# A change to a kernel

A Trainium2 kernel in raw Bass for eight cores. Each change is traced through the code before it is run; then its result is given, and at the end why.

## The inputs

From the reference program:

~~~python
D_MODEL = 1024
BATCH = 8
SEQ = 2048
DEPTH = 1
DEC_BATCH = 128
DEC_SEQ = 1
PAST_LEN = 16384
PAGE_SIZE = 128
MIX_WIDTH = D_MODEL
POOL_WINDOWS = (2, 4, 8, 16)
POOL_GROUPS = len(POOL_WINDOWS)
POOL_WIDTH = MIX_WIDTH // 2
POOL_GC = POOL_WIDTH // POOL_GROUPS
POOL_HIST = max(POOL_WINDOWS) - 1
CONV_WIDTH = MIX_WIDTH - POOL_WIDTH
CONV_HEADS = 8
CONV_K = 3
IN_COLS = POOL_WIDTH + 3 * CONV_WIDTH
D_FF = 2816
PLE_DIM = 256
EPS = 1e-6
kernel_name = "hybrid_pool_shortconv_convffn_step"
def setup_inputs(seed: int = 0) -> dict:
    key = jax.random.key(seed)
    ks = iter(jax.random.split(key, 32))
    f32 = jnp.float32
    nrm = lambda shape, s=1.0: (jax.random.normal(next(ks), shape, f32) * s)
    gain = lambda shape: 1.0 + 0.05 * jax.random.normal(next(ks), shape, f32)
    return {
        "x_prompt": nrm((BATCH, SEQ, D_MODEL)),
        "x_sample": nrm((DEC_BATCH, DEC_SEQ, D_MODEL)),
        "state_pool": nrm((DEPTH, DEC_BATCH, POOL_HIST, POOL_WIDTH)),
        "state_conv": nrm((DEPTH, DEC_BATCH, CONV_K - 1, CONV_WIDTH)),
        "state_ffn": nrm((DEPTH, DEC_BATCH, CONV_K - 1, 2 * D_FF)),
        "p_prompt": nrm((DEPTH, BATCH, SEQ, PLE_DIM)),
        "p_sample": nrm((DEPTH, DEC_BATCH, DEC_SEQ, PLE_DIM)),
        "g_mix": gain((DEPTH, D_MODEL)),
        "w_in": nrm((DEPTH, D_MODEL, IN_COLS), D_MODEL ** -0.5),
        "w_pool": nrm((DEPTH, POOL_GROUPS, POOL_GC, POOL_GC), POOL_GC ** -0.5),
        "pool_scale": gain((DEPTH, POOL_WIDTH)),
        "conv_w": nrm((DEPTH, CONV_K, CONV_WIDTH), CONV_K ** -0.5),
        "conv_b": nrm((DEPTH, CONV_WIDTH), 0.02),
        "w_out": nrm((DEPTH, MIX_WIDTH, D_MODEL), MIX_WIDTH ** -0.5),
        "g_ffn": gain((DEPTH, D_MODEL)),
        "w_up": nrm((DEPTH, D_MODEL, 2 * D_FF), D_MODEL ** -0.5),
        "ffn_conv_w": nrm((DEPTH, CONV_K, 2 * D_FF), CONV_K ** -0.5),
        "ffn_conv_b": nrm((DEPTH, 2 * D_FF), 0.02),
        "w_down": nrm((DEPTH, D_FF, D_MODEL), D_FF ** -0.5),
        "g_ple": gain((DEPTH, D_MODEL)),
        "w_ple_gate": nrm((DEPTH, D_MODEL, D_MODEL), D_MODEL ** -0.5),
        "w_ple_proj": nrm((DEPTH, PLE_DIM, D_MODEL), PLE_DIM ** -0.5),
        "g_final": gain((D_MODEL,)),
    }
~~~

## The kernel

This version passes the check below. Parts that the changes do not touch are left out, as marked.

~~~python
import numpy as np
from contextlib import ExitStack
import concourse.bass as bass
import concourse.mybir as mybir
from concourse.bass_utils import run_bass_kernel_spmd
F32 = mybir.dt.float32
F32R = mybir.dt.float32r
AF = mybir.ActivationFunctionType
ALU = mybir.AluOpType
NCORES = 8
NPROMPT = 2048
NS = 16
BW = 416
BN = (416, 416, 416, 408, 408)
BO = (0, 416, 832, 1248, 1656)
NBLK = 5
LASTB = 4
NPR_LAST = BN[LASTB] - NS
TILES = ((0, 1, 2), (3, 4))
SUBS = (((0, 1), (2,)), ((3, 4),))
RSLOT = (1, 2, 3, 0, 1)
GSLOT = (0, 1, 2, 0, 1)
HSLOT = (0, 1, 2, 0, 1)
HBASE = (16, 432, 848, 24, 432)
HW = 848 + BW
ROWW = 432
NSCR = 9
NW = 10
WCOL = 1024
NUNIT = 102
NRS = 5
EPS = 1e-6
GM, GF, GP, GFIN, PSC, CW, CB, FW, FB, NV = 0, 8, 16, 24, 32, 36, 48, 52, 184, 228
POOL_W = (2, 4, 8, 16)
POOL_ROWS = (1, 3, 7, 15)
POOL_OFF = (0, 1, 4, 11)
PARTS = ((0, 8), (8, 14), (14, 22))
class Prog:
    ENGS = ("pe", "act", "dve", "pool", "sp")
    STRICT = ("pool", "dve", "act")
    def __init__(self):
        self.streams = {e: [] for e in self.ENGS}
        self.count = {}
        self.waited = {e: {} for e in self.ENGS}
        self.last_write = {}
        self.readers = {}
    def _deps(self, eng, r, w):
        deps = []
        for k in r:
# ... lines 50 to 67 left out
        for s, v in best.items():
            if self.waited[eng].get(s, 0) < v:
                self.waited[eng][s] = v
                waits.append((s, v))
        return waits
    def op(self, eng, fn, r=(), w=(), sem=None, inc=1, tok_eng=None):
        waits = self._deps(eng, r, w)
        semname = sem if sem is not None else "s_" + eng
        v = self.count.get(semname, 0) + inc
        self.count[semname] = v
        tok = (semname, v, tok_eng if tok_eng is not None else eng)
        self.streams[eng].append((waits, fn, semname, inc))
        for k in r:
            self.readers.setdefault(k, []).append(tok)
        for k in w:
            self.last_write[k] = tok
            self.readers[k] = []
        return tok
    def dma(self, queue, sem, fn, r=(), w=()):
        return self.op(queue, fn, r, w, sem=sem, inc=16, tok_eng="dma:" + sem)
def build_program():
    nc = bass.Bass("TRN2", target_bir_lowering=False, dynamic_dma_scratch_size=2048)
    P = Prog()
    def din(name, shape):
        return nc.dram_tensor(name, shape, F32, kind="ExternalInput").ap()
    def dout(name, shape):
        return nc.dram_tensor(name, shape, F32, kind="ExternalOutput").ap()
# ... lines 95 to 111 left out
    with es:
        def sb(name, shape, dt=F32):
            return es.enter_context(nc.sbuf_tensor(name, shape, dt))
        R = sb("R", [128, 4, 8, BW])
        H = sb("H", [128, 8, HW], F32R)
        GB = sb("GB", [128, 8, 3 * BW], F32R)
        SCR = sb("SCR", [128, NSCR, 2, ROWW])
        WS = sb("WS", [128, NW, WCOL], F32R)
        RS = sb("RS", [128, NRS, BW])
        WP = sb("WP", [128, 4, 128], F32R)
        VEC = sb("VEC", [128, NV])
        ONES = sb("ONES", [128, 128], F32R)
        EPSV = sb("EPSV", [128, 1])
        DUMMY = sb("DUMMY", [128, 2])
        HSM = sb("HSM", [128, 8, 2])
        HSU = sb("HSU", [128, 4, 16])
        HSF = sb("HSF", [128, 8, 2])
        FBASE = sb("FBASE", [128, 44, NS])
        CBASE = sb("CBASE", [128, 4, NS])
        POOLS = sb("POOLS", [128, 4, NS])
        INVC = sb("INVC", [128, 4, 16])
        UOUT = sb("UOUT", [128, 4, 31])
        COUT = sb("COUT", [128, 4, 18])
        FOUT = sb("FOUT", [128, 44, 18])
        PS = es.enter_context(nc.psum_tensor("PS", [128, 8, 512], F32))
# ... lines 137 to 142 left out
        sems = {n: es.enter_context(nc.semaphore(n)) for n in sem_names}
        def vcol(c):
            return VEC[:, c:c + 1]
        def dve(fn, r, w):
            P.op("dve", fn, r=r, w=w)
        def act(out, in_, func, r, w, **kw):
            P.op("act", (lambda e: e.activation(out=out, in_=in_, func=func, **kw)), r=r, w=w)
        def tt(out, in0, in1, op, r, w, eng="dve"):
            P.op(eng, (lambda e: e.tensor_tensor(out=out, in0=in0, in1=in1, op=op)), r=r, w=w)
        def stt(out, in0, scalar, in1, op0, op1, r, w):
            P.op("dve", (lambda e: e.scalar_tensor_tensor(out=out, in0=in0, scalar=scalar, in1=in1,
                                                          op0=op0, op1=op1)), r=r, w=w)
        def pcopy(out, in_, r, w):
            P.op("pool", (lambda e: e.tensor_copy(out=out, in_=in_)), r=r, w=w)
        def Rb(b, k):
            return R[:, RSLOT[b], k, 0:BN[b]]
        def rkey(b, k):
            return ("R", RSLOT[b], k)
        def Rs(S, k):
            n = BN[S[0]]
            return R[:, RSLOT[S[0]]:RSLOT[S[0]] + len(S), k, 0:n]
        def Hb(b, k, halo=0):
            return H[:, k, HBASE[b] - halo:HBASE[b] + BN[b]]
        def hrk(b, k, halo=0):
            ks = [("H", k, HSLOT[b])]
            if halo:
                ks.append("Hh" if HSLOT[b] == 0 else ("H", k, HSLOT[b] - 1))
            return ks
        def Gb(b, k):
            o = GSLOT[b] * BW
            return GB[:, k, o:o + BN[b]]
        def gkey(b, k):
            return ("GB", k, GSLOT[b])
        def Gs(S, k):
            o = GSLOT[S[0]] * BW
            return GB[:, k, o:o + len(S) * BW].rearrange("p (b c) -> p b c", b=len(S))[:, :, 0:BN[S[0]]]
        def scr(i, S, a=0, z=None):
            z = BN[S[0]] if z is None else z
            return SCR[:, i, 0:len(S), 16 + a:16 + z]
        def psv(bank, S, a=0, z=None):
            z = BN[S[0]] if z is None else z
            return PS[:, bank:bank + len(S), a:z]
# ... lines 185 to 187 left out
        def banks(n):
            for i in list(cool):
                cool[i] -= n
                if cool[i] <= 0:
                    del cool[i]
            p = rr["ps"]
            for _ in range(16):
                if n == 2 and p % 2:
                    p = (p + 1) % 8
                if not any((p + i) in held or (p + i) in cool for i in range(n)):
                    rr["ps"] = (p + n) % 8
                    return p
                p = (p + 1) % 8
            raise AssertionError("banks")
        def pkeys(bank, S):
            return [("ps", bank + i) for i in range(len(S))]
        def hold_stat():
            for c in (7, 6, 5, 4):
                if c not in held:
                    held.add(c)
                    return c
            raise AssertionError("stat banks")
        kept = {"scr": set(), "rs": set()}
        def ring(what, n):
            s = rr[what]
            for _ in range(n):
                if s not in kept[what]:
                    rr[what] = (s + 1) % n
                    return s
                s = (s + 1) % n
            raise AssertionError(what)
        def next_scr():
            return ring("scr", NSCR)
        def next_rs():
            return ring("rs", NRS)
        nunits = NUNIT * len(TILES)
# ... lines 224 to 245 left out
        def take():
            i = ust["next"]
            ust["next"] += 1
            assert i < ust["issued"], "unit not issued"
            return i
        def done(i):
            ust["done"].add(i)
            issue_units()
        def wlhs(i, nk):
            v = WS[:, i % NW, 0:nk * 128].rearrange("p (k o) -> p k o", k=nk)
            return lambda k: v[:, k, :]
        def wkey(i):
            return ("w", i % NW)
        def pe_run(items, r, w):
            def fn(e):
                ins = None
                for (o, l, m, st, sp) in items:
                    ins = e.matmul(o, l, m, start=st, stop=sp)
                return ins
            P.op("pe", fn, r=r, w=w)
        def mm(bank, S, lhs, rhs, rk, nk, wk, halo=0, mid=()):
            items, keys = [], list(wk)
            for bi, b in enumerate(S):
                for k in range(nk):
                    items.append((PS[:, bank + bi, 0:BN[b] + halo], lhs(k), rhs(b, k), k == 0, k == nk - 1))
                    keys += rk(b, k)
                if bi == 0 and mid:
                    pe_run(items, keys, pkeys(bank, S))
                    run(mid)
                    items = []
            if items:
                pe_run(items, keys, pkeys(bank, S))
        def mm_kouter(outs, rhs, rk, nk, wk, halo=0, order=None, breaks=None):
            order = order or tuple(range(nk))
            for i, k in enumerate(order):
                items, keys, wkeys = [], list(wk), []
                for (bank, S, lhs) in outs:
                    for bi, b in enumerate(S):
                        items.append((PS[:, bank + bi, 0:BN[b] + halo], lhs(k), rhs(b, k), i == 0, i == nk - 1))
                        keys += rk(b, k)
                    wkeys += pkeys(bank, S)
                pe_run(items, keys, wkeys)
                if breaks:
                    run(breaks.get(i, ()))
        def run(fns):
            for f in fns:
                f()
        class Norm:
            def __init__(self, b, sq, alt=(), src=None, pairs=0, eng=None, chain=0):
                self.pairs = pairs
                self.chain = chain
                self.eng = eng
                self.src = src or (lambda k: (Rb(b, k), rkey(b, k)))
                self.b = b
                self.sq = sq
                self.alt = alt
                self.bank = hold_stat()
                self.cnt = 0
                self.done_sq = []
                self.pend = []
            def square(self, k):
                b = self.b
                ap, key = self.sq(k)
                ap = ap[:, 0:BN[b]]
                x, xk = self.src(k)
                if k in self.alt:
                    tt(ap, x, x, ALU.mult, r=[xk], w=[key])
                else:
                    act(ap, x, AF.Square, r=[xk], w=[key])
                self.done_sq.append((ap, key))
                if k < self.chain:
                    a0, k0 = self.done_sq[0]
                    if k:
                        tt(a0, a0, ap, ALU.add, r=[k0, key], w=[k0], eng=self.eng)
                    if k == self.chain - 1:
                        self.pend.append((a0, k0))
                elif k >= 2 * self.pairs:
                    self.pend.append((ap, key))
                elif k % 2 and self.eng:
                    self.pair(k // 2)
            def pair_last(self):
                if self.pairs == 4:
                    self.pair(3, "dve")
            def pair(self, m, eng=None):
                (a0, k0), (a1, k1) = self.done_sq[2 * m:2 * m + 2]
                tt(a0, a0, a1, ALU.add, r=[k0, k1], w=[k0], eng=eng or self.eng)
                self.pend.append((a0, k0))
            def total(self):
                return 8 - self.pairs - (self.chain - 1 if self.chain else 0)
            def mm(self, n=1):
                for _ in range(n):
                    if not self.pend:
                        return
                    ap, key = self.pend.pop(0)
                    st, sp = self.cnt == 0, self.cnt == self.total() - 1
                    self.cnt += 1
                    pe_run([(PS[:, self.bank, 0:BN[self.b]], ONES[:, :], ap, st, sp)],
                           [key, "ONES"], [("ps", self.bank)])
            def copy(self):
                self.close(AF.Identity, self.in_sbuf())
                self.free()
            def close(self, func, dst):
                self.mm(8)
                assert self.cnt == self.total()
                self.rs, self.rk = dst
                act(self.rs, PS[:, self.bank, 0:BN[self.b]], func, r=[("ps", self.bank), "EPSV"],
                    w=[self.rk], bias=EPSV[:, 0:1], scale=1.0 / 1024.0)
            def in_sbuf(self):
                self.slot = next_rs()
                kept["rs"].add(self.slot)
                return RS[:, self.slot, 0:BN[self.b]], ("rs", self.slot)
            def last_use(self):
                if self.rk[0] == "rs":
                    kept["rs"].discard(self.slot)
                else:
                    self.free()
            def free(self):
                held.discard(self.bank)
                cool[self.bank] = 5
            def root(self):
                act(self.rs, self.rs, AF.Exp, r=[self.rk], w=[self.rk], scale=-0.5)
            def finish(self, sbuf=False):
                self.close(AF.Ln, self.in_sbuf() if sbuf else (PS[:, self.bank, 0:BN[self.b]], ("ps", self.bank)))
                if sbuf:
                    self.free()
                self.root()
            def finish_copied(self):
                act(self.rs, self.rs, AF.Ln, r=[self.rk], w=[self.rk])
                self.root()
        def sq_H(b):
            return lambda k: (Hb(b, k), ("H", k, HSLOT[b]))
        def sq_G(slot, ks=(0, 1, 2, 3, 6, 7, 0, 1)):
            def f(k):
                return GB[:, ks[k], slot * BW:slot * BW + BW], ("GB", ks[k], slot)
            return f
        def sq_spare(k):
            q = k if k < 6 else k - 5
            kk, o = 6 + q % 2, q // 2
            return GB[:, kk, o * BW:o * BW + BW], ("GB", kk, o)
        def apply_h(nm, gcol, k):
            b = nm.b
            x, xk = nm.src(k)
            stt(Hb(b, k), x, vcol(gcol + k), nm.rs, ALU.mult, ALU.mult,
                r=[xk, nm.rk, "VEC"], w=[("H", k, HSLOT[b])])
            if k == 7:
                nm.last_use()
        def apply_y(nm, k):
            b = nm.b
            stt(Rb(b, k), Rb(b, k), vcol(GFIN + k), nm.rs, ALU.mult, ALU.mult,
                r=[rkey(b, k), nm.rk, "VEC"], w=[rkey(b, k)])
            if k == 7:
                nm.last_use()
        def y_out(b):
            P.dma("sp", "semY%d" % b, (lambda e: e.dma_start(out=yT[b], in_=R[:, RSLOT[b], :, :])),
                  r=[rkey(b, k) for k in range(8)])
        def x_in(b, sem, k0=0, k1=8, after=(), eng="sp"):
            P.dma(eng, "semX%d" % sem, (lambda e: e.dma_start(
                out=R[:, RSLOT[b], k0:k1, :], in_=xT[b, :, k0:k1, :])),
                r=after, w=[rkey(b, k) for k in range(k0, k1)])
        def ptv(b, k):
            return GB[:, 4 + k, GSLOT[b] * BW:GSLOT[b] * BW + BN[b]]
        def ptk(b):
            return [("GB", 4, GSLOT[b]), ("GB", 5, GSLOT[b])]
        def p_in(b):
            o = GSLOT[b] * BW
            P.dma("pool", "semPT%d" % b, (lambda e: e.dma_start(out=GB[:, 4:6, o:o + BW], in_=pT[b])), w=ptk(b))
        RAW = R[:, RSLOT[3], :, :].rearrange("p k c -> p (k c)")
        U2 = RAW[:, 0:4 * ROWW].rearrange("p (g c) -> p g c", g=4)
        class Row:
            def __init__(self, slot=None, g=None):
                self.slot, self.g = slot, g
                self.key = ("ur", g) if slot is None else ("scr", slot)
            def at(self, a, z, bi=0, nb=1):
                if self.slot is None:
                    return U2[:, self.g:self.g + 1, 16 + a:16 + z]
                return SCR[:, self.slot, bi:bi + nb, 16 + a:16 + z]
        def scr_rows():
            out = []
            for _ in range(4):
                i = next_scr()
                kept["scr"].add(i)
                out.append(Row(i))
            return out
        def history(bi, rows, src, src_bi, n):
            for g in range(4):
                o = rows[g].at(-16, 0, bi)
                if src is None:
                    P.op("pool", (lambda e, o=o: e.memset(o, 0.0)), w=[rows[g].key])
                elif src == "HSU":
                    pcopy(o, HSU[:, g:g + 1, :], r=["HSU"], w=[rows[g].key])
                else:
                    act(o, src[g].at(n - 16, n, src_bi), AF.Copy, r=[src[g].key], w=[rows[g].key])
        P.dma("pool", "semC", lambda e: e.dma_start(out=VEC[:, :], in_=vec_d), w=["VEC"])
        for q in range(4):
            x_in(0, q, 2 * q, 2 * q + 2)
        P.op("dve", lambda e: e.memset(ONES[:, :].bitcast(F32), 1.0), w=["ONES"])
        P.op("dve", lambda e: e.memset(EPSV[:, :], EPS), w=["EPSV"])
        act(DUMMY[:, 0:1], EPSV[:, 0:1], AF.Ln, r=["EPSV"], w=["DUMMY"])
        r01 = scr_rows()
        history(0, r01, None, 0, 0)
        gate_first[0] = [rkey(0, 0)]
        issue_units(limit=4)
        x_in(1, 4, 0, 4, after=[("w", 0)])
        x_in(1, 5, 4, 6)
        x_in(1, 8, 6, 8)
        x_in(2, 6, 0, 4)
        x_in(2, 7, 4, 8)
        P.op("pool", (lambda e: e.memset(H[:, :, 0:16].bitcast(F32), 0.0)), w=["Hh"])
        for g, wdw in enumerate(POOL_W):
            P.op("pool", (lambda e, g=g, wdw=wdw: e.memset(INVC[:, g, :], 1.0 / wdw)), w=[("INVC", g)])
            for c in range(wdw - 1):
                P.op("pool", (lambda e, g=g, c=c: e.memset(INVC[:, g, c:c + 1], 1.0 / (c + 1))),
                     w=[("INVC", g)])
        gate_first[4] = [rkey(2, 4)]
        issue_units(limit=8)
        P.dma("pool", "semWP", lambda e: e.dma_start(out=WP[:, :, :], in_=w_pool_d), w=["WP"])
        issue_units()
        raw = [rkey(3, k) for k in range(8)]
        def state_in():
            first = raw + [("ur", g) for g in range(4)]
            P.dma("sp", "semS", lambda e: e.dma_start(out=RAW[:, 0:416], in_=spn_d), w=first)
            P.dma("sp", "semS", lambda e: e.dma_start(out=RAW[:, 416:544], in_=sc_d.rearrange("p a b -> p (a b)")),
                  w=["raw2"])
            P.dma("sp", "semS", lambda e: e.dma_start(out=RAW[:, 544:1952],
                                                      in_=sf_d.rearrange("p a b -> p (a b)")), w=["raw3"])
            for kk in raw + ["raw2", "raw3"]:
                P.last_write[kk] = ("semS", P.count["semS"], "dma:semS")
            P.dma("sp", "semO", lambda e: e.dma_start(out=nfs_d, in_=sf_d[:, 1, :]))
            P.dma("sp", "semO", lambda e: e.dma_start(out=ncs_d, in_=sc_d[:, 1, :]))
            P.dma("sp", "semO", lambda e: e.dma_start(out=nps_d, in_=sp_d[:, 1:15, :]))
        def state_bases():
            def bc(c, n):
                return VEC[:, c:c + n].unsqueeze(2).to_broadcast([128, n, NS])
            s0 = RAW[:, 544:1248].rearrange("p (c s) -> p c s", s=NS)
            s1 = RAW[:, 1248:1952].rearrange("p (c s) -> p c s", s=NS)
            c0 = RAW[:, 416:480].rearrange("p (c s) -> p c s", s=NS)
            c1 = RAW[:, 480:544].rearrange("p (c s) -> p c s", s=NS)
            rr_ = ["raw2", "raw3", "VEC"] + raw
            tt(FBASE[:, :, :], s0, bc(FW, 44), ALU.mult, r=rr_, w=["FBASE"])
            tt(s1, s1, bc(FW + 44, 44), ALU.mult, r=rr_, w=["raw3"])
            tt(CBASE[:, :, :], c0, bc(CW, 4), ALU.mult, r=rr_, w=["CBASE"])
            tt(c1, c1, bc(CW + 4, 4), ALU.mult, r=rr_, w=["raw2"])
            tt(FBASE[:, :, :], FBASE[:, :, :], s1, ALU.add, r=rr_ + ["FBASE"], w=["FBASE"])
            tt(CBASE[:, :, :], CBASE[:, :, :], c1, ALU.add, r=rr_ + ["CBASE"], w=["CBASE"])
            tt(FBASE[:, :, :], FBASE[:, :, :], bc(FB, 44), ALU.add, r=["FBASE", "VEC"], w=["FBASE"])
            tt(CBASE[:, :, :], CBASE[:, :, :], bc(CB, 4), ALU.add, r=["CBASE", "VEC"], w=["CBASE"])
            for g in range(4):
                o = POOL_OFF[g] * NS
# ... lines 494 to 498 left out
        def u_groups(b, uu, bk, gs, breaks=None):
            mm_kouter([(bk[g], (b,), wlhs(uu[g], 8)) for g in gs], lambda b_, k: Hb(b_, k),
                      lambda b_, k: hrk(b_, k), 8, [wkey(uu[g]) for g in gs], breaks=breaks)
        def u_evac(b, bi, bk, rows, gs=range(4), nm=None):
            n = BN[b]
            for g in gs:
                o, i = rows[g].at(0, n, bi), PS[:, bk[g]:bk[g] + 1, 0:n]
                if nm:
                    tt(o, i, nm.rs.unsqueeze(1), ALU.mult, r=[("ps", bk[g]), nm.rk], w=[rows[g].key])
                else:
                    act(o, i, AF.Copy, r=[("ps", bk[g])], w=[rows[g].key])
        def raw_h(b, k):
            act(Hb(b, k), Rb(b, k), AF.Identity, r=[rkey(b, k), "VEC"], w=[("H", k, HSLOT[b])], scale=vcol(GM + k))
        def pool_chain(S, g, U):
            wdw = POOL_W[g]
            n = BN[S[0]]
            nb = len(S)
            st = {}
            ops = []
            def first():
                st["cur"], st["dst"] = next_scr(), next_scr()
                kept["scr"].update((st["cur"], st["dst"]))
                tt(SCR[:, st["cur"], 0:nb, 2:16 + n], U.at(-14, n, 0, nb), U.at(-15, n - 1, 0, nb), ALU.add,
                   r=[U.key], w=[("scr", st["cur"])])
            def add(sh):
                cur, dst, lo = st["cur"], st["dst"], 2 * sh
                tt(SCR[:, dst, 0:nb, lo:16 + n], SCR[:, cur, 0:nb, lo:16 + n],
                   SCR[:, cur, 0:nb, lo - sh:16 + n - sh], ALU.add, r=[("scr", cur)], w=[("scr", dst)])
                st["cur"], st["dst"] = dst, cur
            def last():
                cur, dst = st["cur"], st["dst"]
                stt(Gs(S, g), scr(cur, S), 1.0 / wdw, U.at(0, n, 0, nb), ALU.mult, ALU.subtract,
                    r=[("scr", cur), U.key], w=[gkey(b, g) for b in S])
                if S[0] == 0:
                    tt(SCR[:, dst, 0, 0:15], SCR[:, cur, 0, 16:31], INVC[:, g, 0:15], ALU.mult,
                       r=[("scr", cur), ("INVC", g)], w=[("scr", dst)])
                    tt(Gb(0, g)[:, 0:15], SCR[:, dst, 0, 0:15], U.at(0, 15)[:, 0, :], ALU.subtract,
                       r=[("scr", dst), U.key], w=[gkey(0, g)])
                if LASTB in S:
                    bi = S.index(LASTB)
                    us = U.at(NPR_LAST, n, bi)[:, 0, :]
                    pcopy(UOUT[:, g, :], U.at(NPR_LAST - 15, n, bi)[:, 0, :], r=[U.key], w=["UOUT"])
                    tt(SCR[:, dst, 0, 0:NS], us, POOLS[:, g, :], ALU.add,
                       r=[U.key, ("POOLS", g)], w=[("scr", dst)])
                    stt(Gb(LASTB, g)[:, NPR_LAST:n], SCR[:, dst, 0, 0:NS], 1.0 / wdw, us, ALU.mult, ALU.subtract,
                        r=[("scr", dst), U.key], w=[gkey(LASTB, g)])
                kept["scr"].difference_update((cur, dst))
                if U.slot is not None:
                    kept["scr"].discard(U.slot)
            ops.append(first)
            for i in range(g):
                ops.append(lambda sh=2 << i: add(sh))
            ops.append(last)
            return ops
        def pool_mm(S, g):
            bk = banks(len(S))
            mm(bk, S, lambda k: WP[:, g, :], lambda b, k: Gb(b, g), lambda b, k: [gkey(b, g)], 1, ["WP"])
            act(Gs(S, g), psv(bk, S), AF.Identity, r=pkeys(bk, S) + ["VEC"], w=[gkey(b, g) for b in S],
                scale=vcol(PSC + g))
        def conv_unit(j, S, lhs, wk, fill, nf, pm=()):
            n = BN[S[0]]
            def grp(which, halo):
                bk = banks(len(S))
                l, w_ = lhs[which], wk[which]
                mm(bk, S, l, lambda b, k: Hb(b, k, halo), lambda b, k: hrk(b, k, halo), 8, [w_], halo=halo)
                return bk
            bcg = grp("cg", 2)
            CG = next_scr()
            act(scr(CG, S, -2), psv(bcg, S, 0, n + 2), AF.Copy, r=pkeys(bcg, S), w=[("scr", CG)])
            bhv = grp("hv", 2)
            CH = CG
# ... lines 570 to 572 left out
            A = next_scr()
# ... lines 574 to 594 left out
        def add_r(S, bk, oc):
            tt(Rs(S, oc), psv(bk, S), Rs(S, oc), ALU.add,
               r=pkeys(bk, S) + [rkey(b, oc) for b in S], w=[rkey(b, oc) for b in S])
        def proj_block(b, units, nk, norm, hooks, kout=4, last=False, order=None, brk=None):
            S = (b,)
# ... lines 600 to 618 left out
        def spread(nm, gcol):
            hk = {}
            for oc, ks in ((-1, (0, 1, 2)), (1, (3, 4)), (2, (5,)), (3, (6, 7))):
                hk[oc] = [lambda k=k: apply_h(nm, gcol, k) for k in ks]
            return hk, {4: [nm.finish]}
        def up(j, S, ws, post=(), mid=(), pre=(), steps=False):
            n = BN[S[0]]
            post = list(post)
            accs = []
            for q, c in ((0, j), (1, 22 + j)):
                bk = banks(len(S))
                rhs, rk = (lambda b, k: Hb(b, k, 2)), (lambda b, k: hrk(b, k, 2))
                if steps and q == 0:
                    mm_kouter([(bk, S, wlhs(ws[q], 8))], rhs, rk, 8, [wkey(ws[q])], halo=2)
                else:
                    mm(bk, S, wlhs(ws[q], 8), rhs, rk, 8, [wkey(ws[q])], halo=2, mid=mid if q == 0 else ())
                A = next_scr()
                if LASTB in S:
                    act(FOUT[:, c, :], PS[:, bk + S.index(LASTB), NPR_LAST:n + 2], AF.Copy,
                        r=pkeys(bk, S), w=["FOUT"])
                act(scr(A, S), psv(bk, S, 2, n + 2), AF.Identity, r=pkeys(bk, S) + ["VEC"], w=[("scr", A)],
                    scale=vcol(FW + 88 + c), bias=vcol(FB + c))
                if q == 0:
                    run(pre)
                for d in (1, 2):
                    stt(scr(A, S), psv(bk, S, 2 - d, n + 2 - d), vcol(FW + 44 * (2 - d) + c), scr(A, S),
                        ALU.mult, ALU.add, r=pkeys(bk, S) + [("scr", A), "VEC"], w=[("scr", A)])
                if LASTB in S:
                    bi = S.index(LASTB)
                    stt(SCR[:, A, bi, 16 + NPR_LAST:16 + n], PS[:, bk + bi, 2 + NPR_LAST:2 + n],
                        vcol(FW + 88 + c), FBASE[:, c, :], ALU.mult, ALU.add,
                        r=pkeys(bk, S) + ["FBASE", "VEC"], w=[("scr", A)])
                accs.append(A)
                if post:
                    run(post.pop(0))
            a_, v_ = accs
            act(scr(a_, S), scr(a_, S), AF.Silu, r=[("scr", a_)], w=[("scr", a_)])
            jo = j - [p for p in PARTS if p[0] <= j < p[1]][0][0]
            tt(Gs(S, jo), scr(a_, S), scr(v_, S), ALU.mult, r=[("scr", a_), ("scr", v_)],
               w=[gkey(b, jo) for b in S], eng="pool")
        def down_sub(subs, nk, hooks):
            for gi, ocs in enumerate(((0, 1), (2, 3), (4, 5), (6, 7)) if len(subs) > 1 else
                                     ((0, 1, 2), (3, 4), (5, 6), (7,))):
                u = [take() for _ in ocs]
                for S in subs:
                    outs = [(banks(len(S)), S, wlhs(x, nk)) for x in u]
                    rhs = lambda b_, k: Gb(b_, k)
                    rk = lambda b_, k: [gkey(b_, k)]
                    if gi == 0:
                        mm_kouter(outs, rhs, rk, nk, [wkey(x) for x in u])
                    for c, (bk, S_, l) in enumerate(outs):
                        if gi:
                            mm(bk, S_, l, rhs, rk, nk, [wkey(u[c])])
                        add_r(S, bk, ocs[c])
                for x in u:
                    done(x)
                run(hooks.get(gi, ()))
        def gate_block(b, gu, pu, hooks, mids, last, early=()):
            S = (b,)
            n = BN[b]
            nm = Norm(b, sq_G(GSLOT[b]), pairs=0 if b == LASTB else 4 if b < 3 else 3)
            for oc in range(8):
                final = b == LASTB and oc == 7
                bg = banks(1)
                rhs, rk = (lambda b_, k: Hb(b_, k)), (lambda b_, k: hrk(b_, k))
                if oc == 0 and last:
                    mm_kouter([(bg, S, wlhs(gu[oc], 8))], rhs, rk, 8, [wkey(gu[oc])])
                else:
                    mm(bg, S, wlhs(gu[oc], 8), rhs, rk, 8, [wkey(gu[oc])])
                if oc == 0:
                    run(early)
                bp = banks(1)
                pw = pu[oc // 4]
# ... lines 692 to 695 left out
                T = next_scr()
                act(scr(T, S), psv(bg, S), AF.Tanh, r=pkeys(bg, S), w=[("scr", T)], scale=0.5)
                if final:
                    act(DUMMY[:, 1:2], EPSV[:, 0:1], AF.Ln, r=["EPSV"], w=["DUMMY"])
                stt(scr(T, S), scr(T, S), 1.0, psv(bp, S), ALU.add, ALU.mult,
                    r=pkeys(bp, S) + [("scr", T)], w=[("scr", T)])
                run(mids.get(oc, ()))
                tt(Rb(b, oc), SCR[:, T, 0, 16:16 + n], Rb(b, oc), ALU.add,
                   r=[rkey(b, oc), ("scr", T)], w=[rkey(b, oc)], eng="dve" if final else "pool")
                if oc:
                    nm.square(oc - 1)
# ... lines 707 to 710 left out
                elif not nm.pairs and oc >= 3:
                    nm.mm(2 if final else 1)
                run(hooks.get(oc, ()))
                if last:
                    done(gu[oc])
# ... lines 716 to 718 left out
        def p_half(b):
            o = GSLOT[b] * BW
            v = GB[:, 4:6, o:o + BN[b]]
            act(v, v, AF.Copy, r=ptk(b), w=ptk(b), scale=0.5)
        def seq_do(*fns):
            run(fns)
        def applies(f, nm, g, ks):
            return [(lambda k=k: f(nm, g, k)) for k in ks]
        def ys(nm, ks):
            return [(lambda k=k: apply_y(nm, k)) for k in ks]
        n0 = Norm(0, sq_G(0, range(8)), alt=range(8))
        for k in range(8):
            raw_h(0, k)
            n0.square(k)
            n0.mm()
        n0.finish(True)
        late = {}
        X4S = (4, 5, 6, 7)
        X4 = SCR[:, 4:8, :, :].rearrange("p s b c -> p (s b) c")
        def x4_src(k):
            return X4[:, k, 0:BN[4]], ("scr", X4S[k // 2])
        for t, blks in enumerate(TILES):
            subs = SUBS[t]
            lastt = t == len(TILES) - 1
            uu = [take() for _ in range(4)]
            rows = {}
            if t == 0:
                rows[(0, 1)] = r01
                r2 = rows[(2,)] = [Row(g=g) for g in range(4)]
                bk = [banks(1) for _ in range(4)]
                for g in range(4):
                    u_groups(0, uu, bk, (g,))
                    u_evac(0, 0, bk, r01, (g,), n0)
                n1 = Norm(1, sq_G(1, range(8)), alt=(1, 2, 3, 5, 7))
                for ks in ((0, 1, 2, 3), (4, 5), (6, 7)):
                    for k in ks:
                        raw_h(1, k)
                    for k in ks:
                        if k in n1.alt:
                            n1.square(k)
                for k in (0, 4, 6):
                    n1.square(k)
                history(1, r01, r01, 0, BN[0])
                run(applies(apply_h, n0, GM, range(8)))
                bk = [banks(1) for _ in range(4)]
                u_groups(1, uu, bk, range(4), {5: [lambda: n1.mm(4)], 7: [lambda: n1.mm(4)]})
                n2 = Norm(2, sq_G(2, range(8)))
                for k in range(4):
                    raw_h(2, k)
                n1.finish(True)
                u_evac(1, 1, bk, r01, range(4), n1)
                for k in range(4, 8):
                    raw_h(2, k)
                for k in range(8):
                    n2.square(k)
                history(0, r2, r01, 1, BN[1])
                bk = [banks(1) for _ in range(2)]
                u_groups(2, uu, bk, (0, 1), {7: [lambda: n2.mm(4)]})
                run(applies(apply_h, n1, GM, range(8)))
                bk += [banks(1) for _ in range(2)]
                u_groups(2, uu, bk, (2, 3), {3: [lambda: n2.mm(4)]})
                n2.finish(True)
                u_evac(2, 0, bk, r2, range(4), n2)
                run(applies(apply_h, n2, GM, range(8)))
                pcopy(HSU[:, :, :], U2[:, :, BW:BW + 16], r=[("ur", g) for g in range(4)], w=["HSU"])
            else:
                for bi, b in enumerate(blks):
                    rws = rows[(b,)] = scr_rows()
                    history(0, rws, "HSU", 0, 0)
                    bk = [banks(1) for _ in range(2)]
                    u_groups(b, uu, bk, (0, 1))
                    u_evac(b, 0, bk, rws, (0, 1))
                    bk += [banks(1) for _ in range(2)]
                    u_groups(b, uu, bk, (2, 3))
                    u_evac(b, 0, bk, rws, (2, 3))
                    run(late.get(b, ()))
                    if b == 3:
                        for g in range(4):
                            pcopy(HSU[:, g:g + 1, :], rws[g].at(BN[b] - 16, BN[b]), r=[rws[g].key], w=["HSU"])
                        for g in range(4):
                            run(pool_chain((3,), g, rws[g]))
            for u in uu:
                done(u)
            if t == 0:
                pcopy(HSM[:, :, :], H[:, :, 848 + BW - 2:848 + BW].bitcast(F32),
                      r=[("H", k, 2) for k in range(8)], w=["HSM"])
            cu = [take()]
            if t == 0:
                seq_ = [((0, 1), 0), ((0, 1), 1), ((2,), 0), ((0, 1), 2), ((2,), 1), ((0, 1), 3), ((2,), 2), ((2,), 3)]
                pms = {(1, 0): [((0, 1), 0)], (1, 1): [((0, 1), 1)], (2, 0): [((2,), 0)], (2, 1): [((2,), 1)],
                       (3, 0): [((0, 1), 2)], (3, 1): [((0, 1), 3)]}
                rest = [((2,), 2), ((2,), 3)]
            else:
                seq_ = [((4,), g) for g in range(4)]
                pms = {(0, 0): [((3,), 0), ((3,), 1)], (1, 0): [((3,), 2)], (2, 0): [((3,), 3)]}
                rest = [((4,), g) for g in range(4)]
            todo = list(late.get("conv", ()))
            for S, g in seq_:
                todo += pool_chain(S, g, rows[S][g])
            def fill(n):
                for _ in range(n):
                    if todo:
                        todo.pop(0)()
            for j in range(4):
                while len(cu) < 3 * j + 3:
                    cu.append(take())
                lhs = {a: wlhs(cu[3 * j + i], 8) for i, a in enumerate(("cg", "hv", "bg"))}
                wk = {a: wkey(cu[3 * j + i]) for i, a in enumerate(("cg", "hv", "bg"))}
                ss = subs if not (lastt and j == 3) else tuple((b,) for b in blks)
                for si, S in enumerate(ss):
                    nf = (1, 0, 2) if t == 0 else ((2, 0, 5) if j < 3 else (1, 0, 1))
                    conv_unit(j, S, lhs, wk, fill, nf, pms.get((j, si), ()))
                for i in range(3):
                    done(cu[3 * j + i])
            fill(len(todo))
            if t == 0:
                state_in()
            else:
                pcopy(H[:, :, HBASE[3] - 2:HBASE[3]], HSF[:, :, :], r=["HSF"], w=["Hh"])
            wo = [take() for _ in range(8)]
            prev = None
            for bi, b in enumerate(blks):
                nm = Norm(b, sq_H(b), chain=5 if bi == len(blks) - 1 else 8, eng='pool')
                hk, brk = spread(prev, GF) if prev is not None else ({}, None)
                if prev is None:
                    for i, (S_, g) in enumerate(rest):
                        hk.setdefault(8 - len(rest) + i - 1, []).append(lambda S_=S_, g=g: pool_mm(S_, g))
                proj_block(b, wo, 8, nm, hk, brk=brk, last=(bi == len(blks) - 1), order=(0, 1, 2, 4, 5, 6, 3, 7))
                prev = nm
            for pi, (j0, j1) in enumerate(PARTS):
                j = j0
                if pi == 0:
                    w3 = [[take(), take()] for _ in range(3)]
                    ss = subs if not lastt else tuple((b,) for b in blks)
                    pr = prev
                    seq3 = [(q, S) for S in ss for q in range(3)]
                    for si, (q, S) in enumerate(seq3):
                            if si == 0:
                                up(q, S, w3[q], mid=[pr.finish], pre=applies(apply_h, pr, GF, (0, 1)),
                                   post=[applies(apply_h, pr, GF, range(2, 8))])
                            else:
                                up(q, S, w3[q], steps=lastt and S == (4,) and q == 0)
                            if not any(q_ == q for q_, _ in seq3[si + 1:]):
                                run([lambda x=x: done(x) for x in w3[q]])
                    if t == 0:
                        pcopy(HSF[:, :, :], H[:, :, 848 + BW - 2:848 + BW].bitcast(F32),
                              r=[("H", k, 2) for k in range(8)], w=["HSF"])
                    j = 3
                while j < j1:
                    wi = [take(), take()]
                    ss = subs if not (lastt and j == j1 - 1) else tuple((b,) for b in blks)
                    for S in ss:
                        up(j, S, wi)
                    for x in wi:
                        done(x)
                    j += 1
                hk = {}
                if t == 0 and pi == 0:
                    hk = {0: [state_bases], 1: [lambda: x_in(3, 11)]}
                if t == 0 and pi == 1:
                    nrm["n1", 3] = n3 = Norm(3, sq_spare, chain=8, eng='pool')
                    hk[0] = [lambda k=k: n3.square(k) for k in range(4)]
                    hk[1] = [lambda k=k: n3.square(k) for k in range(4, 8)]
                    hk[3] = [lambda: n3.finish(True)]
                if t == 1 and pi == 0:
                    for i, nm in enumerate(nrm["y"][1:]):
                        hk[2 * i] = ys(nm, (0, 1, 2, 3))
                        hk[2 * i + 1] = ys(nm, (4, 5, 6, 7)) + [lambda nm=nm: y_out(nm.b)]
                if pi < 2:
                    down_sub(subs, j1 - j0, hk)
            wd = [take() for _ in range(8)]
            act(DUMMY[:, 0:1], EPSV[:, 0:1], AF.Ln, r=["EPSV"], w=["DUMMY"])
            if t == 0:
                kept["scr"].update(X4S)
# ... lines 893 to 895 left out
            for bi, b in enumerate(blks):
                nm = Norm(b, sq_H(b), chain=5 if bi == len(blks) - 1 else 8, eng='pool')
                hk, brk = spread(prev, GP) if prev is not None else ({}, None)
                if t == 0 and bi:
                    if bi == 1:
                        nrm["n1", 4] = n4 = Norm(4, sq_G(0), src=x4_src, pairs=4, eng='pool')
                    for q in range(4):
                        hk.setdefault(4 + q, []).append(lambda k=4 * bi - 4 + q: n4.square(k))
                    if bi == 2:
                        hk[1].append(lambda: n4.mm(4))
                if bi == len(blks) - 1:
                    hk.setdefault(4, []).append(lambda: p_half(blks[0]))
                proj_block(b, wd, 8, nm, hk, brk=brk, last=(bi == len(blks) - 1))
                p_in(b)
                prev = nm
            if lastt:
                def out_dma(dst, src, r):
                    P.dma("sp", "semO", (lambda e: e.dma_start(out=dst, in_=src)), r=r)
# ... lines 914 to 917 left out
            for q in range(2):
                gu += [take(), take()]
                pu.append(take())
                gu += [take(), take()]
            pr = prev
            fin = None
            for bi, b in enumerate(blks):
                lastb = bi == len(blks) - 1
                hk = {i: [] for i in range(8)}
                md = {i: [] for i in range(8)}
                if not lastb:
                    hk[6] += [lambda b=blks[bi + 1]: p_half(b)]
                early = ()
                if bi == 0:
                    if t == 0:
                        n4 = nrm["n1", 4]
                        early = [pr.finish, lambda: n4.finish(True)]
                    else:
                        early = [pr.finish]
                    q = applies(apply_h, pr, GP, range(8))
                    for i in range(2, 7):
                        md[i].append(q.pop(0))
                        if i in (3, 4, 5):
                            hk[i].append(q.pop(0))
                else:
                    fp = fin
                    hk[0] += [lambda fp=fp: seq_do(lambda: fp.square(7), fp.pair_last)]
                    if t == 0:
                        hk[2] += [fp.copy]
                        nrm.setdefault("y", []).append(fp)
                    else:
                        hk[0] += [fp.finish]
                        q = ys(fp, range(8))
                        for i in range(2, 6):
                            md[i].append(q.pop(0))
                            hk[i].append(q.pop(0))
                        hk[7] += [lambda fp=fp: y_out(fp.b)]
                if t == 0 and bi == 1:
                    n3 = nrm["n1", 3]
                    hk[0] += [lambda: pcopy(H[:, :, 22:24], HSM[:, :, :], r=["HSM"],
                                            w=["Hh"] + [("H", k, 0) for k in range(8)])]
                    q = applies(apply_h, n3, GM, range(8))
                    for i in range(8):
                        md[i].append(q.pop(0))
                fin = gate_block(b, gu, pu, hk, md, lastb, early)
            if not lastt:
                nrm["y"].append(fin)
                y0, fl = nrm["y"][0], fin
                kept["scr"].difference_update(X4S)
                fl.square(7)
                fl.pair_last()
                n4, y1 = nrm["n1", 4], nrm["y"][1]
                run(applies(apply_h, n4, GM, range(8)))
                late = {3: [lambda: fl.mm(8), y0.finish_copied, y1.finish_copied, lambda: fl.finish(True)],
                        "conv": ys(y0, range(8)) + [lambda: seq_do(lambda: y_out(0), lambda: x_in(4, 9))]}
            else:
                fin.square(7)
                fin.finish()
                b = fin.b
                for q, (k0, k1) in enumerate(((0, 3), (3, 5), (5, 7), (7, 8))):
                    for k in range(k0, k1):
                        apply_y(fin, k)
                    P.dma("sp", "semYL%d" % q, (lambda e, k0=k0, k1=k1: e.dma_start(
                        out=yT[b, :, k0:k1, :], in_=R[:, RSLOT[b], k0:k1, :])),
                        r=[rkey(b, k) for k in range(k0, k1)])
        assert ust["next"] == nunits
        final_waits = [(s, P.count[s]) for s in sem_names
                       if s in P.count and (s == "semO" or s.startswith("semY"))]
        with nc.Block() as block:
            def emit(eng_name, e, extra_waits=()):
                for (waits, fn, semname, inc) in P.streams[eng_name]:
                    for (s, v) in waits:
                        e.wait_ge(sems[s], v)
                    ins = fn(e)
                    ins.then_inc(sems[semname], inc)
                for (s, v) in extra_waits:
                    e.wait_ge(sems[s], v)
            @block.tensor
            def _(e):
                emit("pe", e)
            @block.scalar
            def _(e):
                emit("act", e)
            @block.vector
            def _(e):
                emit("dve", e)
            @block.gpsimd
            def _(e):
                emit("pool", e)
            @block.sync
            def _(e):
                emit("sp", e, final_waits)
    return nc
def _pack_vec(inp):
    v = np.zeros((128, NV), np.float32)
    v[:, GM:GM + 8] = inp["g_mix"][0].reshape(8, 128).T
    v[:, GF:GF + 8] = inp["g_ffn"][0].reshape(8, 128).T
    v[:, GP:GP + 8] = inp["g_ple"][0].reshape(8, 128).T
    v[:, GFIN:GFIN + 8] = inp["g_final"].reshape(8, 128).T
    v[:, PSC:PSC + 4] = inp["pool_scale"][0].reshape(4, 128).T
    for k in range(3):
# ... lines 1019 to 1023 left out
def _pack_weights(inp):
    out = np.zeros((NUNIT, 128, WCOL), np.float32)
    pos = [0]
    def put(rows, cols):
        nk = rows.shape[0] // 128
        m = rows[:, cols].reshape(nk, 128, -1).transpose(1, 0, 2).reshape(128, -1)
        out[pos[0], :, 0:m.shape[1]] = m
        pos[0] += 1
    def rng(*starts):
        return np.concatenate([np.arange(s, s + 128) for s in starts])
# ... lines 1034 to 1055 left out
def _blocks(a, nk):
    out = np.zeros((NBLK, 128, nk, BW), np.float32)
    for b in range(NBLK):
        out[b, :, :, 0:BN[b]] = a[:, BO[b]:BO[b] + BN[b]].reshape(nk, 128, BN[b]).transpose(1, 0, 2)
    return out
def kernel(**inp):
# ... lines 1062 to 1116 left out
~~~

## The check

Each version is built for the chip and then run in the instruction-level simulator with its race detector on. The run must end, and the outputs must be finite and agree with the reference within bounds. A version can fail by a data race, a semaphore race, a deadlock, NaN or inf, wrong values, a read of memory that it has not written, or a refusal by the build. The simulator fills memory that was never written with NaN and refuses most reads of bytes that still belong to an earlier tile.

## Change 1, to the kernel above

~~~diff
--- before.py
+++ after.py
@@ -432,7 +432,7 @@
                 if src is None:
                     P.op("pool", (lambda e, o=o: e.memset(o, 0.0)), w=[rows[g].key])
                 elif src == "HSU":
-                    pcopy(o, HSU[:, g:g + 1, :], r=["HSU"], w=[rows[g].key])
+                    act(o, HSU[:, g:g + 1, :], AF.Copy, r=["HSU"], w=[rows[g].key])
                 else:
                     act(o, src[g].at(n - 16, n, src_bi), AF.Copy, r=[src[g].key], w=[rows[g].key])
         P.dma("pool", "semC", lambda e: e.dma_start(out=VEC[:, :], in_=vec_d), w=["VEC"])
@@ -762,7 +762,7 @@
                 run(applies(apply_h, n0, GM, range(8)))
                 bk = [banks(1) for _ in range(4)]
                 u_groups(1, uu, bk, range(4), {5: [lambda: n1.mm(4)], 7: [lambda: n1.mm(4)]})
-                n2 = Norm(2, sq_G(2, range(8)))
+                n2 = Norm(2, sq_G(2, range(8)), alt=(0, 1, 2, 3))
                 for k in range(4):
                     raw_h(2, k)
                 n1.finish(True)
@@ -774,11 +774,13 @@
                 history(0, r2, r01, 1, BN[1])
                 bk = [banks(1) for _ in range(2)]
                 u_groups(2, uu, bk, (0, 1), {7: [lambda: n2.mm(4)]})
-                run(applies(apply_h, n1, GM, range(8)))
+                ap1 = applies(apply_h, n1, GM, range(8))
+                run(ap1[0:5])
                 bk += [banks(1) for _ in range(2)]
                 u_groups(2, uu, bk, (2, 3), {3: [lambda: n2.mm(4)]})
                 n2.finish(True)
                 u_evac(2, 0, bk, r2, range(4), n2)
+                run(ap1[5:8])
                 run(applies(apply_h, n2, GM, range(8)))
                 pcopy(HSU[:, :, :], U2[:, :, BW:BW + 16], r=[("ur", g) for g in range(4)], w=["HSU"])
             else:
@@ -791,10 +793,11 @@
                     bk += [banks(1) for _ in range(2)]
                     u_groups(b, uu, bk, (2, 3))
                     u_evac(b, 0, bk, rws, (2, 3))
-                    run(late.get(b, ()))
                     if b == 3:
                         for g in range(4):
-                            pcopy(HSU[:, g:g + 1, :], rws[g].at(BN[b] - 16, BN[b]), r=[rws[g].key], w=["HSU"])
+                            act(HSU[:, g:g + 1, :], rws[g].at(BN[b] - 16, BN[b]), AF.Copy, r=[rws[g].key],
+                                w=["HSU"])
+                        run(late[b])
                         for g in range(4):
                             run(pool_chain((3,), g, rws[g]))
             for u in uu:
@@ -854,7 +857,7 @@
                     seq3 = [(q, S) for S in ss for q in range(3)]
                     for si, (q, S) in enumerate(seq3):
                             if si == 0:
-                                up(q, S, w3[q], mid=[pr.finish], pre=applies(apply_h, pr, GF, (0, 1)),
+                                up(q, S, w3[q], mid=[lambda: pr.finish(lastt)], pre=applies(apply_h, pr, GF, (0, 1)),
                                    post=[applies(apply_h, pr, GF, range(2, 8))])
                             else:
                                 up(q, S, w3[q], steps=lastt and S == (4,) and q == 0)
@@ -946,9 +949,9 @@
                         hk[2] += [fp.copy]
                         nrm.setdefault("y", []).append(fp)
                     else:
-                        hk[0] += [fp.finish]
+                        hk[1] += [fp.finish]
                         q = ys(fp, range(8))
-                        for i in range(2, 6):
+                        for i in range(3, 7):
                             md[i].append(q.pop(0))
                             hk[i].append(q.pop(0))
                         hk[7] += [lambda fp=fp: y_out(fp.b)]
@@ -972,11 +975,23 @@
                         "conv": ys(y0, range(8)) + [lambda: seq_do(lambda: y_out(0), lambda: x_in(4, 9))]}
             else:
                 fin.square(7)
+                b = fin.b
+                PK = (1, 4)
                 fin.finish()
-                b = fin.b
+                slot = next_rs()
+                RP, rpk = RS[:, slot, 0:BN[b]], ("rs", slot)
+                pscr = {k: next_scr() for k in PK}
+                for k in PK:
+                    act(scr(pscr[k], (b,))[:, 0, :], Rb(b, k), AF.Identity, r=[rkey(b, k), "VEC"],
+                        w=[("scr", pscr[k])], scale=vcol(GFIN + k))
+                act(RP, fin.rs, AF.Copy, r=[fin.rk], w=[rpk])
                 for q, (k0, k1) in enumerate(((0, 3), (3, 5), (5, 7), (7, 8))):
                     for k in range(k0, k1):
-                        apply_y(fin, k)
+                        if k in PK:
+                            tt(Rb(b, k), scr(pscr[k], (b,))[:, 0, :], RP, ALU.mult,
+                               r=[("scr", pscr[k]), rpk], w=[rkey(b, k)], eng="pool")
+                        else:
+                            apply_y(fin, k)
                     P.dma("sp", "semYL%d" % q, (lambda e, k0=k0, k1=k1: e.dma_start(
                         out=yT[b, :, k0:k1, :], in_=R[:, RSLOT[b], k0:k1, :])),
                         r=[rkey(b, k) for k in range(k0, k1)])
~~~

### Trace

1. The hunks in order.
- a: `history`, "HSU" branch: `pcopy` (Pool) becomes an ACT Copy. It reads HSU and writes 16 history columns of an SCR row.
- b: `n2` gets `alt=(0,1,2,3)`, so four squares into GB slot 2 move from ACT to DVE.
- c: `apply_h` of n1 is split. k=0..4 stay and k=5..7 run after `u_evac(2,...)`. It touches H slot 1 and n1's RS slot.
- d: tile 1: the HSU saves become ACT Copies, and `late[3]` runs after them.
- e: `pr.finish(lastt)`: in tile 1 the root goes to an RS slot rather than the PSUM stat bank.
- f: tile 1 gate: `fp.finish` moves from hk[0] to hk[1], and the `ys` hooks from 2..5 to 3..6.
- g: tail: new RS slot RP, two SCR slots, and two Pool multiplies for k=1 and 4.

2. Hunks a and d. Shapes: `HSU[:, g:g+1, :]` and `rows[g].at(-16,0,0)` are both [128,1,16] F32 in SBUF. The existing last branch of `history` uses the same ACT form. The first writer is tile 0's `pcopy(HSU..., w=["HSU"])`, and the block-3 read declares `r=["HSU"]`, so ACT waits on s_pool. Block 3 then saves with `w=["HSU"]` four times on ACT, and block 4 reads on ACT. The ordering inside ACT rests on `_deps`, which is partly left out; "act" is listed in `STRICT`. The source `rws[g]` was written on ACT by `u_evac` under `rows[g].key`, which the save reads. `late` has only the keys 3 and "conv", so `late.get(4, ())` was empty and nothing is dropped. Between the old and new positions of `late[3]` lie only the four saves, which take no bank or ring slot.

3. Hunk b. `tt(ap, x, x, ALU.mult, r=[xk], w=[key])` writes F32R GB from R on DVE, with both inputs starting at partition 0. n0 (`alt=range(8)`) uses this form too. The keys are ("R",3,k) and ("GB",k,2), and `n2.mm` reads `key`. pairs=0 and chain=0, so all 8 are still queued: `mm(4)` twice gives cnt = 8 = `total()`.

4. Hunk c. Can n1's RS slot be handed out before k=7? n0 takes slot 0 and releases it at its k=7. n1 takes slot 1 and `kept["rs"].add`. `n2.finish(True)` calls `next_rs()` with the pointer at 2 and gets slot 2, as before. Slot 1 is discarded at `ap1[7]`, before any further `next_rs`. Is H slot 1 for k=5..7 read while it is still unnormalised? `u_groups(2,...)` reads `Hb(2,k)` with halo 0, columns 848..1263, key ("H",k,2). H slot 1 spans 432..847. Its next readers are the `conv_unit` matmuls, built after `run(ap1[5:8])`, with the halo key from `hrk`. `apply_h` reads R slot 2, which nothing writes in between. The split is harmless.

5. Hunk e, ring count in tile 1. Tile 0 hands out: n0→0, n1→1, n2→2; GF finishes are in PSUM; n3→3; n4 in the gate's `early`→4; y0.copy→0; y1.copy→1. n3 releases 3 in gate block 1, and n4 releases 4 after the gate. `fl.finish(True)` in `late[3]` gets 2. y0 releases 0 in "conv". At the tile-1 `up`, kept = {1,2} and the pointer is 3, so `pr` gets slot 3. The write declares ("rs",3), so it waits for n3's DVE readers. In tile 0 `lastt` is False and the behaviour is unchanged.

6. Hunk e, banks. In tile 1, `ss = ((3,),(4,))` and pr is block 4's norm. `mm` issues block 3's matmuls, then `run(mid)`. `close` still asserts the count. `free()` now comes at finish rather than at k=7 and sets `cool=5`. The stat bank is read by the Ln ACT under ("ps",bank), so a later matmul writing that bank waits on it. `last_use` takes the `"rs"` branch and discards slot 3. The applies read `nm.rs` from SBUF through `nm.rk`. The lambda captures `pr` and `lastt` and runs inside the same `up` call, so the binding is right.

7. Hunk f. fp is block 3's final norm, with pairs=3, so total = 5. In block 4's loop, hk[0] runs `fp.square(7)` and `pair_last` (a no-op for 3 pairs), and hk[1] runs finish. The ys go md[3]=k0, hk[3]=k1, md[4]=k2, hk[4]=k3, md[5]=k4, hk[5]=k5, md[6]=k6, hk[6]=k7, all after finish at oc=1. `y_out(3)` at hk[7] follows k7. With `lastb` true, hk[6] holds no `p_half`.

8. Can the pending squares of fp be overwritten before the delayed matmuls? fp's squares live in `sq_G(0)`, GB column slot 0. Block 4's norm uses `sq_G(1)`, columns 416.., and its projection reads `ptv(4,k)`, also slot 1. The printed oc=1 code writes nothing to slot 0. Lines 692–695 and 707–710 of `gate_block` are left out. The stat bank stays `held` until k7, now one oc later. Two of 8 banks are held and `banks(1)` has room: the bank cools for 4 allocations of one bank while another stays held, which leaves 6 free. DVE reads fp's bank while PE writes other banks, since `banks` skips `held`.

9. Hunk g, slots. The pointer is 4 after step 5. The later finishes in tile 1 are in PSUM, and y1 and y2 released 1 and 2 in the part-0 down hooks. RP therefore gets slot 4, with key ("rs",4). The two `next_scr()` calls give consecutive distinct slots. The last T (oc=7) may not be among them with a ring of 9, and any reuse is covered by `w=[("scr",...)]`. Shapes: `scr(i,(4,))[:,0,:]` is columns 16..423 of 432, [128,408], matching `Rb(4,k)` and RP.

10. Hunk g, data. ACT writes `R·g` to SCR after reading ("R",1,k), which Pool last wrote in the gate. Then `act(RP, fin.rs, Copy)` reads PSUM after `root()` under `fin.rk`. Pool's `tt` has two SBUF inputs and an SBUF output. The Trainium skill ("PSUM — Partial Sum Buffer") bars GpSimd from PSUM, and the copy to RP keeps it out. The result (R·g)·rs equals `apply_y`'s product. The Pool write to `rkey(b,k)` waits for the ACT reader, and `fin.square` readers, through the readers list. The DMAs for (0,3) and (3,5) read those keys and wait on s_pool. `last_use` still fires at k=7.

11. Is there a PSUM collision in hunk g? The same page states that two different engines on one bank and quadrant at once collide, reads against reads included. `act(RP, fin.rs, ...)` reads the stat bank on ACT with `r=[fin.rk]`, and `apply_y(fin,0)` reads it on DVE with `r=[..., nm.rk]`. Both follow the Exp. The printed `op` records both only as readers, and no printed line makes the DVE read wait for the Copy; on ACT two Identity ops sit ahead of the Copy, so overlap is plausible. The rule sits in `_deps`, lines 50–67, left out. The printed code gives indirect evidence: in `up`, `act(FOUT, PS[bk+...], r=pkeys)` and DVE `stt` reads of the same bank are ordered by SCR key A. In `gate_block`, ACT reads bg and DVE reads bp. In `spread`, only DVE reads a finished root. So no printed passing site has an unordered ACT and DVE read pair of one bank, except as `_deps` may serialise "ps" keys. The pair is new, and no printed line closes it.

12. Weighing. Steps 2–10 close on keys and counts. The remaining fault is step 11: the ACT Copy into RP against DVE's `apply_y(fin,0)`, two reads of one PSUM bank with no printed order. It carries no write, so it counts only as a bank conflict and not as a byte race, and `_deps` may order "ps" readers. Both accesses wait on the same Exp under `fin.rk`, which fixes the values each reads. The forecast is a pass, with a bank conflict as the main risk.

Verdict before the run: it passes the check (chance of passing: 66 in 100).

### Result

The version failed with a data race.

~~~text
PsumBankConflict: PSUM bank conflict (core 0): DVE READ(PS) and the earlier Activation READ(PS) both use PSUM bank 6, partitions 0-31, and nothing orders them: the earlier instruction is Activation instruction #591 and engine DVE is only synchronized with Activation instructions through #588.
Prior Instruction I-6223 : ACT Activation out=[dt.float32@RS_set+1664:[[2080, 128], [1, 408]]] in=[dt.float32@PS_set+3072:[[4096, 128], [1, 408]], 0, 1, 0] func=ActivationFunctionType.Copy  update:S[s_act]++1
Current Instruction I-8009 : DVE TensorScalarPtr out=[dt.float32@R_set+3328:[[13312, 128], [1, 408]]] in=[dt.float32@R_set+3328:[[13312, 128], [1, 408]], dt.float32@VEC_set+24:[[228, 128], [1, 1]], dt.float32@PS_set+3072:[[4096, 128], [1, 408]]] op0=AluOpType.mult reverse0=False op1=AluOpType.mult reverse1=False apply_transpose=False is_tensor_scalar_addr=False is_scalar_tensor_tensor=True is_tensor_tensor_scan=False negate_second_output=False  update:S[s_dve]++1
~~~

## Trying a fix

Step 11 found this: bank 6 is PS_set+3072; Activation #591 copies it to RS slot 4 (+1664), while DVE's apply_y(fin,0) is synchronized only through #588. The read needs an edge from the Copy; declaring fin.rk written there supplies it and keeps apply_y's PSUM operand.

~~~diff
--- before.py
+++ after.py
@@ -985,5 +985,5 @@
                     act(scr(pscr[k], (b,))[:, 0, :], Rb(b, k), AF.Identity, r=[rkey(b, k), "VEC"],
                         w=[("scr", pscr[k])], scale=vcol(GFIN + k))
-                act(RP, fin.rs, AF.Copy, r=[fin.rk], w=[rpk])
+                act(RP, fin.rs, AF.Copy, r=[fin.rk], w=[rpk, fin.rk])
                 for q, (k0, k1) in enumerate(((0, 3), (3, 5), (5, 7), (7, 8))):
                     for k in range(k0, k1):
~~~

The Copy becomes the last writer under fin.rk, so the first DVE apply_y waits for its s_act count, and the later ones follow it on DVE. The Copy waits only on work recorded earlier, so no cycle arises; slots, banks and bytes stay the same. Pool's two multiplies read only RP and the SCR slots. The remaining risk is a fault elsewhere in the other hunks that this message, arising at the tail, could have hidden; it looks small. Chance of passing: 93 in 100.

The patched version passed the check.

The run confirms the edge from the Copy to DVE's reads; the patched version was not run on a chip. It cures the fault, though "The read needs an edge from the Copy" is too narrow: keeping ACT off the bank would serve too. DVE's first multiply now also waits for the two Identity ops, because they stand ahead of the Copy on ACT; the hazard itself needs only the wait for the Copy. No hunk was tested alone.

## Why change 1 failed

The rule comes from the Trainium skill, "PSUM — Partial Sum Buffer": two engines on one bank and quadrant at once collide, reads against reads included. Before the change the Exp was ACT's last access to that bank, so DVE's wait on `nm.rk` kept the engines apart. By that page a chip is harmed when the reads overlap: status 1004 and mostly wrong read data.

The trace in hindsight. Step 11 found the exact pair and ended "The pair is new, and no printed line closes it." Step 12 then discounted it: "`_deps` may order "ps" readers". That rested the pass on an unseen line. The printed `op` stores reads only in `self.readers`, and step 11 had itself found no passing site with two unordered readers of a bank, so nothing supported the hope.

Two other statements in step 12 mislead. That the pair "counts only as a bank conflict and not as a byte race" gives no relief, because the result reports this PSUM bank conflict as a data race, and the check fails a version for a data race. "Both accesses wait on the same Exp under `fin.rk`, which fixes the values each reads" is false: the page cited in step 11 says colliding readers mostly get wrong data.

Step 9's slot 4 for RP holds. The trace named no second fault, and the patched version showed none.

To carry over. When a change makes a second engine access a PSUM bank, find the printed wait that orders it against the other engine's accesses, reads included, to the same bank and quadrant. A wait on the same writer does not order two readers, and the check already reports such an unordered read pair as a bank conflict.
